# A change to a kernel

A Trainium2 kernel in raw Bass. Each change is traced through the code before it is run; then its result is given, and at the end why.

## The inputs

From the reference program:

~~~python
D_MODEL = 1024
BATCH = 1
SEQ = 128
DEPTH = 1
DEC_BATCH = 1
DEC_SEQ = 512
PAST_LEN = 128
GRID_W = 64
N_FOURIER_GROUPS = 4
FOURIER_GROUP_DIM = 128
D_FOURIER = N_FOURIER_GROUPS * FOURIER_GROUP_DIM
RWKV_HEAD_DIM = 64
D_RWKV = D_MODEL
N_RWKV_HEADS = D_RWKV // RWKV_HEAD_DIM
LORA_W = 64
LORA_A = 64
LORA_G = 128
N_DIR = 2
SHORT_CONV = 3
GN_EPS = 64e-5
N_EXPERTS = 16
CAPACITY_FACTOR = 2
D_EXPERT = 2048
LN_EPS = 1e-5
DEEPNORM_ALPHA = (2.0 * DEPTH) ** 0.25
DEEPNORM_BETA = (8.0 * DEPTH) ** -0.25
IN_WIDTHS = (D_FOURIER, 3 * D_RWKV, N_DIR * LORA_W, N_DIR * LORA_A, LORA_G, D_MODEL, D_MODEL)
D_IN = sum(IN_WIDTHS)
SPLIT_POINTS = tuple(sum(IN_WIDTHS[:i + 1]) for i in range(len(IN_WIDTHS) - 1))
kernel_name = "fnet_rwkv7_ec_moe_diffusion_step"
_drawn_inputs = setup_inputs
def setup_inputs(seed: int = 0) -> dict:
    key = jax.random.key(seed)
    ks = iter(jax.random.split(key, 40))
    nrm = lambda shape, s: jax.random.normal(next(ks), shape, jnp.float32) * s
    D, R, H, N, E, L = D_MODEL, D_RWKV, N_RWKV_HEADS, RWKV_HEAD_DIM, N_EXPERTS, DEPTH
    conv_center = jnp.zeros((SHORT_CONV, 1), jnp.float32).at[SHORT_CONV // 2].set(1.0)
    return {
        "x_prompt": nrm((BATCH, SEQ, D), 1.0),
        "x_sample": nrm((DEC_BATCH, DEC_SEQ, D), 1.0),
        "state_fwd": nrm((DEC_BATCH, L, H, N, N), 0.5),
        "state_bwd": nrm((DEC_BATCH, L, H, N, N), 0.5),
        "c": nrm((DEC_BATCH, D), 1.0),
        "c_ctx": nrm((D,), 1.0),
        "w_ada": nrm((L, D, 6 * D), 0.5 * D ** -0.5),
        "b_ada": nrm((L, 6 * D), 0.02),
        "w_in": nrm((L, D, D_IN), D ** -0.5),
        "conv_w": conv_center + nrm((L, SHORT_CONV, 3 * R), 0.2),
        "w_decay0": jax.random.uniform(next(ks), (L, N_DIR, R), jnp.float32, -6.0, -1.0),
        "w_decay_up": nrm((L, N_DIR, LORA_W, R), 0.1 * LORA_W ** -0.5),
        "a0": nrm((L, N_DIR, R), 0.1),
        "a_up": nrm((L, N_DIR, LORA_A, R), 0.1 * LORA_A ** -0.5),
        "g_up": nrm((L, LORA_G, R), LORA_G ** -0.5),
        "k_k": 0.85 + nrm((L, R), 0.05),
        "k_a": 1.0 + nrm((L, R), 0.05),
        "r_k": nrm((L, H, N), 0.1),
        "gn_g": 1.0 + nrm((L, R), 0.05),
        "gn_b": nrm((L, R), 0.02),
        "w_fo": nrm((L, D_FOURIER, D), D_FOURIER ** -0.5),
        "w_ro": nrm((L, R, D), R ** -0.5),
        "w_out": nrm((L, D, D), DEEPNORM_BETA * D ** -0.5),
        "ln1_g": 1.0 + nrm((L, D), 0.05),
        "ln1_b": nrm((L, D), 0.02),
        "w_router": nrm((L, D, E), D ** -0.5),
        "w_e1": nrm((L, E, D, D_EXPERT), D ** -0.5),
        "w_e3": nrm((L, E, D, D_EXPERT), D ** -0.5),
        "w_e2": nrm((L, E, D_EXPERT, D), DEEPNORM_BETA * D_EXPERT ** -0.5),
        "ln2_g": 1.0 + nrm((L, D), 0.05),
        "ln2_b": nrm((L, D), 0.02),
    }
def setup_inputs(seed=0):
    import zlib
    import numpy as np
    out = dict(_drawn_inputs(seed))
    spreads = {}
    factors = {'state_fwd': 8.0,
     'state_bwd': 8.0,
     'w_decay_up': 7.616,
     'gn_g': 27.6,
     'gn_b': 64.0,
     'ln1_b': 2.833,
     'ln2_b': 2.772}
    for name, (base, spread) in spreads.items():
        noise = np.random.default_rng([zlib.crc32(name.encode()), seed]).standard_normal(out[name].shape)
        drawn = base * np.exp(spread * noise) if base else spread * noise
        out[name] = __import__('jax').numpy.asarray(drawn.astype(out[name].dtype))
    for name, factor in factors.items():
        out[name] = (out[name] * factor).astype(out[name].dtype)
    return out
~~~

## The kernel

This version passes the check below. Parts that the changes do not touch are left out, as marked.

~~~python
from contextlib import ExitStack
import numpy as np
import concourse.bass as bass
from concourse import mybir
F32, F32R, BF16 = mybir.dt.float32, mybir.dt.float32r, mybir.dt.bfloat16
ALU = mybir.AluOpType
ACT = mybir.ActivationFunctionType
P = 128
DM = 1024
KD = DM // P
LAT, CTX = 512, 128
TOK = LAT + CTX
NT = TOK // P
CT = NT - 1
HD = 64
# ... lines 16 to 18 left out
NE = 16
DE = 2048
CAP_L, CAP_C = 2 * LAT // NE, 2 * CTX // NE
CAP = CAP_L + CAP_C
FQ = 4
FW = DE // FQ
LEVELS = 7
DECAY = float(np.exp(-0.5))
ALPHA = float(2.0 ** 0.25)
# ... lines 28 to 57 left out
    c["iota_slot"] = np.tile(np.arange(1, CAP + 1, dtype=np.float32), (P, 1))
# ... lines 59 to 61 left out
def front_phase(nc, d, ident, x, hT, lora):
    CW, CP, NR = 256, 4, 6
    RW = CP * CW
    NL = 3 * P
    with ExitStack() as ctx:
        sb = lambda n, s: ctx.enter_context(nc.sbuf_tensor(n, s, F32))
        sem = lambda n: ctx.enter_context(nc.semaphore(n))
# ... lines 69 to 71 left out
        bias, mod = sb("b_ada_sb", [P, NR, CW]), sb("mod_sb", [P, NR, CW])
# ... lines 73 to 78 left out
        wide = [ctx.enter_context(nc.psum_tensor(f"ps_in{j}", [P, 1024], F32)) for j in range(4)]
# ... lines 80 to 83 left out
        s_mtr, s_mt, s_out = sem("s_modT_tr"), sem("s_modT"), sem("s_mod_out")
        s_w, s_dft = sem("s_w_first"), sem("s_dft")
        s_tr, s_ht = sem("s_x_tr"), [sem("s_hT_dve"), sem("s_hT_act")]
# ... lines 87 to 168 left out
            def turn_x(k):
                if k >= 3:
                    pe.wait_ge(s_ht[(k - 3) % 2], (k - 3) // 2 + 1)
                for t in range(NT):
                    if k == 0:
                        pe.wait_ge(s_x[t], 16)
                    last = pe.transpose(wide[k % 3][:, t * P:(t + 1) * P], x[:, t, k * P:(k + 1) * P], ident[:, :])
                last.then_inc(s_tr, 1)
# ... lines 177 to 257 left out
def scan_phase(nc, d, ident, hT, lora, spare):
    NG, NPROB = NT, 4
    ORDER = [0, 3, 1, 2, 4]
    POS = {g: n for n, g in enumerate(ORDER)}
    GROUPS, CHUNKS, BANKS = ((0, 2), (2, 4), (4, 5)), (slice(0, 4, 3), slice(1, 3, 1), slice(4, 5, 1)), ((0, 1), (2, 3), (4, 5))
# ... lines 263 to 267 left out
    HALVES = (slice(0, HD), slice(HD, P))
# ... lines 269 to 275 left out
    with ExitStack() as ctx:
        sb = lambda n, s, dt=F32: ctx.enter_context(nc.sbuf_tensor(n, s, dt))
        sem = lambda n: ctx.enter_context(nc.semaphore(n))
# ... lines 279 to 287 left out
        sg = [sb(f"sg{n}", [P, TOK]) for n in range(2)]
        rate = [sb(f"rate{n}", [P, TOK]) for n in range(2)]
        G, e1, e2 = sb("G_T", [P, TOK]), sb("e1_T", [P, TOK]), sb("e2_T", [P, TOK])
        AR = [[sb(f"AR{m}{n}", [P, NT, 2, P]) for n in range(2)] for m in range(2)]
        K = [sb(f"K{n}", [P, TOK]) for n in range(2)]
        B = [sb(f"B{n}", [P, TOK]) for n in range(2)]
# ... lines 294 to 298 left out
        TT, M = [spare[:, n * NG * NPROB * P:(n + 1) * NG * NPROB * P].rearrange("p (g q n) -> p g q n", g=NG, q=NPROB)
# ... lines 300 to 304 left out
        S = [[sb(f"S{m}{n}", [P, P]) for n in range(2)] for m in range(2)]
# ... lines 306 to 320 left out
        s_turn, s_kk, s_pe_turn = sem("s_turn"), sem("s_kk"), sem("s_pe_turn")
# ... lines 322 to 334 left out
        s_mu, s_yc, s_ysq, s_g, s_gs, s_var, s_vare, s_std, s_yg, s_ygo = (
            sem("s_mean_mm"), sem("s_y_centred"), sem("s_y_sq"), sem("s_g_mm"), sem("s_g_sb"), sem("s_var_mm"),
            sem("s_var_eps"), sem("s_std"), sem("s_yg"), sem("s_yg_out"))
        block = ctx.enter_context(nc.Block())
        rows = [("conv_w", 0, 0, 72), ("w_decay0", 1, 0, 16), ("a0", 1, 16, 16), ("k_k", 1, 32, 8), ("k_a", 1, 40, 8),
                ("r_k", 1, 48, 8), ("gn_g", 1, 56, 8), ("gn_b", 1, 64, 8)]
# ... lines 341 to 581 left out
        def _(pe):
# ... lines 583 to 710 left out
            def part(i, m, n, kind):
                at, k = i * 2 * NT + 2 * CHAIN.index(n), CHAIN.index(n) - 1
                for dr in range(2):
# ... lines 714 to 716 left out
                    if kind == "X":
                        if c != CT:
                            pe.wait_ge(s_sp, i * 2 * CT + 2 * n + dr + 1)
                        for h in range(2):
                            cs = slice(h * HD, (h + 1) * HD)
                            last = pe.matmul(X[:, cs], NRR[:, p0 + h, 0, :], Vt[m][:, c, cs], start=(c == CT or h == 0), stop=(c == CT),
                                             skip_group_check=True)
# ... lines 724 to 726 left out
                    if kind == "U":
                        pe.wait_ge(s_xs, at + dr + 1)
                        for h in range(2):
                            cs = slice(h * HD, (h + 1) * HD)
# ... lines 731 to 736 left out
            def output(m, c):
                Y = F[0][:, c * P:(c + 1) * P]
                for dr in range(2):
                    for h in range(2):
                        p, cs = NPROB * POS[c] + 2 * dr + h, slice(h * HD, (h + 1) * HD)
                        pe.matmul(Y[cs, :], U(dr, c)[:, cs], NRR[:, p, 2, :], start=(dr == 0), stop=False, skip_group_check=True)
                        last = pe.matmul(Y[cs, :], Vt[m][:, c, cs], NRR[:, p, 1, :], start=False, stop=(c == CT and dr == 1),
                                         skip_group_check=True)
                if c != CT:
                    for dr in range(2):
                        last = pe.matmul(Y, Sp(dr, c), AR[m][dr][:, c, 1, :], start=False, stop=(dr == 1), skip_group_check=True)
                return last
            def body(i, m, first, last):
# ... lines 750 to 789 left out
                for dr in range(2):
                    last_ = pe.transpose(bank(5)[:, dr * P:(dr + 1) * P], Sctx[dr][:, :], ident[:, :])
# ... lines 792 to 799 left out
        def _(v):
# ... lines 801 to 839 left out
            def operands(i, m, dr, which):
                for n in which:
                    e = (e1, e2)[(3 * dr + n) % 2]
                    v.wait_ge(s_e, 6 * i + 3 * dr + n + 1)
                    if n == 0:
                        ins = v.tensor_tensor(AR[m][dr][:, :, 1, :], chunks(r), chunks(e), ALU.mult)
                    elif n == 1:
                        ins = v.scalar_tensor_tensor(AR[m][dr][:, :, 0, :], chunks(kk), -1.0, chunks(e), ALU.mult, ALU.mult)
                    else:
                        v.tensor_tensor(K[dr][:, :], K[dr][:, :], e[:, :], ALU.mult)
                        ins = v.tensor_tensor(B[dr][:, :], rate[dr][:, :], e[:, :], ALU.mult)
# ... lines 851 to 853 left out
            def front(n, i, m):
                if n in (J_R, J_K, J_V):
# ... lines 856 to 865 left out
                    for c0, c1 in wide:
                        ins = v.scalar_tensor_tensor(dst[:, c0:c1 - 1], ps[:, c0 + 1:c1], cur[m][:, C_CONV2 + n:C_CONV2 + n + 1],
# ... lines 868 to 914 left out
            def masks(i, n):
                g = ORDER[n]
                for dr in range(2):
                    for h in range(2):
                        p = NPROB * n + 2 * dr + h
                        src = b_pair(p)
# ... lines 921 to 926 left out
            def state(i, m, n):
                for dr in range(2):
# ... lines 929 to 931 left out
                    for h in range(2):
                        hs = slice(h * HD, (h + 1) * HD)
                        src, e = b_chain(dr, c)[hs, 2 * P + h * HD:2 * P + (h + 1) * HD], eT[m][hs, dr, 0, c:c + 1]
                        if c == CT:
                            ins = v.tensor_scalar(Sctx[dr][hs, hs], src, e, None, ALU.mult)
# ... lines 937 to 943 left out
            def body(i, m, first, last):
# ... lines 945 to 950 left out
                for rd in range(TOP):
                    for b in range(NGR):
# ... lines 953 to 955 left out
                        if rd < TOP - 1:
                            v.wait_ge(s_dtt, i * NS + n + 1)
                            if rd < TOP - 2:
                                v.tensor_tensor(wide_of(TD, b), wide_of(TD, b), ps_of(b_z(b), b), ALU.add).then_inc(s_tt, 1)
                            else:
                                for hs in HALVES:
                                    ins = v.tensor_tensor(TT[hs, CHUNKS[b], :, hs], wide_of(TD, b)[hs], ps_of(b_z(b), b)[hs], ALU.add)
                                ins.then_inc(s_tt, 1)
                            v.wait_ge(s_dt, i * ND + n + 1)
                            v.tensor_tensor(wide_of(T, b), wide_of(T, b), ps_of(b_dt(b), b), ALU.add).then_inc(s_t, 1)
# ... lines 966 to 972 left out
def merge_phase(nc, d, ident, hT, x1, h2, affT, posT):
    G1, SH2, SC2 = 2 * DM, 3 * DM, 4 * DM
    with ExitStack() as ctx:
        sb = lambda n, s: ctx.enter_context(nc.sbuf_tensor(n, s, F32))
        sem = lambda n: ctx.enter_context(nc.semaphore(n))
# ... lines 978 to 994 left out
        s_w, s_wo, s_vec, s_x = [sem("s_w_merge0"), sem("s_w_merge1")], sem("s_w_out"), sem("s_vec"), sem("s_x_again")
# ... lines 996 to 1006 left out
        def _(sp):
            def load(i, j):
                for n, (src, col) in enumerate(w_src):
                    sp.dma_start(w[j][n][:, :, :], src[:, :, bass.ds(col + (2 * i + j) * P, P)]).then_inc(s_w[j], 16)
# ... lines 1011 to 1016 left out
            for t in range(NT):
                src = d["x_sample"][0, t * P:(t + 1) * P, :] if t < CT else d["x_prompt"][0]
                sp.dma_start(x1[:, t, :], src).then_inc(s_x, 16)
            for j in range(2):
                for dst, col in ((g1b, G1), (sc2, SC2), (sh2, SH2)):
                    sp.dma_start(dst[j][:, :], d["mod"][j:j + 1, col:col + DM].to_broadcast([P, DM])).then_inc(s_vec, 16)
            sp.dma_start(lng[:, :], d["ln1_g"].to_broadcast([P, DM])).then_inc(s_vec, 16)
            sp.dma_start(lnb[:, :], d["ln1_b"].to_broadcast([P, DM])).then_inc(s_vec, 16)
# ... lines 1025 to 1028 left out
            for t in range(NT):
                sp.wait_ge(s_h2, t + 1)
                sp.dma_start(d["x1"][t * P:(t + 1) * P, :], x1[:, t, :]).then_inc(s_x1, 16)
                sp.dma_start(d["h2"][t * P:(t + 1) * P, :], h2[:, t, :]).then_inc(s_x1, 16)
            sp.wait_ge(s_x1, 2 * 16 * NT)
        @block.scalar
        def _(act):
            with act.Fori(0, KD // 2) as i:
                for j in range(2):
                    act.wait_ge(s_mt, 2 * i + j + 1)
                    for n in range(2):
                        act.wait_ge(s_mm, 8 * i + 4 * j + n + 1)
                        act.activation(gate[n][:, :], F[n][:, 0:TOK], ACT.Sigmoid).then_inc(s_gate, 1)
# ... lines 1042 to 1044 left out
            for t in range(NT):
# ... lines 1046 to 1048 left out
                act.activation(h2T[t % 2][:, :, :], F[t % 2][:, :].rearrange("p (k n) -> p k n", k=KD), ACT.Copy).then_inc(s_h2s, 1)
# ... lines 1050 to 1054 left out
        def _(pe):
            with pe.Fori(0, KD // 2) as i:
                for j in range(2):
                    pe.wait_ge(s_w[j], 64 * i + 64)
# ... lines 1059 to 1097 left out
        def _(v):
            v.sem_inc(s_mt, 1)
            with v.Fori(0, KD // 2) as i:
                for j in range(2):
# ... lines 1102 to 1106 left out
                    v.tensor_tensor(mT[:, bass.ds(2 * i + j, 1), :].rearrange("p a n -> p (a n)"), gate[0][:, :], gate[1][:, :],
                                    ALU.add).then_inc(s_mt, 1)
            v.wait_ge(s_vec, 16 * 8)
            v.wait_ge(s_x, 16 * NT)
            for j in range(2):
                v.tensor_scalar(sc2[j][:, :], sc2[j][:, :], 1.0, None, ALU.add)
            for t in range(NT):
                j = t // CT
                y = h2[:, t, :]
# ... lines 1116 to 1118 left out
                v.scalar_tensor_tensor(x1[:, t, :], x1[:, t, :], ALPHA, y, ALU.mult, ALU.add)
# ... lines 1120 to 1125 left out
                v.tensor_scalar(mv[:, 2:3], mv[:, 1:2], LN_EPS, None, ALU.add).then_inc(s_st, 1)
# ... lines 1127 to 1129 left out
                v.tensor_scalar(x1[:, t, :], x1[:, t, :], mv[:, 0:1], mv[:, 3:4], ALU.subtract, ALU.mult)
# ... lines 1131 to 1133 left out
                v.tensor_tensor(x1[:, t, :], x1[:, t, :], lnb[:, :], ALU.add)
# ... lines 1135 to 1137 left out
                v.tensor_tensor(y, y, sh2[j][:, :], ALU.add).then_inc(s_h2, 1)
            for t in range(NT):
                if t == 0:
                    v.wait_ge(s_lg, NT)
                v.tensor_reduce(sm[:, 2:3], F[2][:, t * NE:(t + 1) * NE], mybir.AxisListType.X, ALU.max)
                v.drain()
                v.tensor_scalar(sm[:, 0:1], sm[:, 2:3], -1.0, None, ALU.mult).then_inc(s_mx, 1)
                v.wait_ge(s_ex, t + 1)
                v.reciprocal(sm[:, 3:4], sm[:, 1:2])
                v.drain()
                v.tensor_scalar(affT[:, t, 0:NE], affT[:, t, 0:NE], sm[:, 3:4], None, ALU.mult)
            v.drain().then_inc(s_af, 1)
            v.wait_ge(s_at, 1)
            v.memset(ones[:, :], 1.0)
            v.tensor_copy(work[:, :], F[3][0:NE, 0:TOK])
            v.drain()
            for c0, c1, cap in ((0, LAT, CAP_L), (LAT, TOK, CAP_C)):
                for _ in range(cap // 8):
                    v.max(top8[:, :], work[:, c0:c1])
                    v.drain()
                    v.match_replace(work[:, c0:c1], top8[:, :], work[:, c0:c1], -1.0)
                    v.drain()
            v.tensor_scalar(mask[:, :], work[:, :], 0.0, None, ALU.is_lt)
            v.drain()
            for c0, c1 in ((0, LAT), (LAT, TOK)):
                v.tensor_tensor_scan(pos[:, c0:c1], ones[:, c0:c1], mask[:, c0:c1], float(CAP_L if c0 else 0), ALU.mult, ALU.add)
            v.drain()
            v.tensor_tensor(pos[:, :], pos[:, :], mask[:, :], ALU.mult).then_inc(s_pos, 1)
            v.wait_ge(s_pt, 1)
# ... lines 1167 to 1245 stand in the diff
            sp.wait_ge(s_ln2, 32)
            for j in range(2):
# ... lines 1248 to 1304 stand in the diff
                if not last:
# ... lines 1306 to 1314 stand in the diff
        def _(pe):
            def slots(n):
                pe.wait_ge(s_sel, n + 1)
# ... lines 1318 to 1325 stand in the diff
                if h == 0:
                    pe.wait_ge(s_xg[j], 16 * n + 16)
                if m == 0:
                    pe.wait_ge(s_ids, n + 1)
                else:
                    pe.wait_ge(s_xt, 4 * n + m)
# ... lines 1332 to 1460 stand in the diff
    with ExitStack() as ctx:
        sb = lambda n, s, dt=F32: ctx.enter_context(nc.sbuf_tensor(n, s, dt))
        sem = lambda n: ctx.enter_context(nc.semaphore(n))
        x = sb("x_summed", [P, NT, DM])
        stats, mv = sb("ln2_stats", [P, NT, 2, 6]), sb("ln2_mv", [P, NT, 4])
        s_x = [sem(f"s_x_summed{t}") for t in range(NT)]
        s_st, s_sd, s_rs, s_sc = sem("s_ln2_var"), sem("s_ln2_std"), sem("s_ln2_root"), sem("s_ln2_scaled")
        s_fin, s_out = [sem(f"s_final{t}") for t in range(NT)], sem("s_final_out")
        block = ctx.enter_context(nc.Block())
        @block.sync
        def _(sp):
            for t in range(NT):
                sp.dma_start(x[:, t, :], d["x1"][t * P:(t + 1) * P, :]).then_inc(s_x[t], 16)
            for t in (0, 2, 1, 4, 3):
                sp.wait_ge(s_fin[t], 1)
                dst = d["y_sample"][0, t * P:(t + 1) * P, :] if t < CT else d["y_prompt"][0]
                sp.dma_start(dst, x[:, t, :]).then_inc(s_out, 16)
            sp.wait_ge(s_out, 16 * NT)
        @block.scalar
        def _(act):
            for t in range(NT):
                act.wait_ge(s_st, t + 1)
                act.activation(mv[:, t, 2:3], mv[:, t, 2:3], ACT.Sqrt).then_inc(s_sd, 1)
                if t in ASIDE:
                    act.wait_ge(s_rs, t + 1)
                    act.activation(x[:, t, :], x[:, t, :], ACT.Copy, scale=mv[:, t, 3:4]).then_inc(s_sc, 1)
        @block.gpsimd
        def _(g_):
            for n, t in enumerate(ASIDE):
                g_.wait_ge(s_sc, n + 1)
                g_.tensor_tensor(x[:, t, :], x[:, t, :], lnb[:, :], ALU.add).then_inc(s_fin[t], 1)
        @block.vector
        def _(v):
            for t in range(NT):
# ... lines 1495 to 1500 left out
                v.tensor_scalar(mv[:, t, 2:3], mv[:, t, 1:2], EPS, None, ALU.add).then_inc(s_st, 1)
                v.scalar_tensor_tensor(x[:, t, :], x[:, t, :], mv[:, t, 0:1], lng[:, :], ALU.subtract, ALU.mult)
# ... lines 1503 to 1505 left out
                if t not in ASIDE:
                    v.scalar_tensor_tensor(x[:, t, :], x[:, t, :], mv[:, t, 3:4], lnb[:, :], ALU.mult, ALU.add).then_inc(s_fin[t], 1)
def layer(nc, d):
    sb = lambda ctx, n, s: ctx.enter_context(nc.sbuf_tensor(n, s, F32))
    with ExitStack() as whole:
        ident = sb(whole, "ident_sb", [P, P])
        h_both = sb(whole, "h_both", [P, KD * TOK])
        hT = h_both[:, :].rearrange("p (k t) -> p k t", k=KD)
        h2 = h_both[:, :].rearrange("p (t n) -> p t n", t=NT)
        affT, posT = sb(whole, "affT", [P, NT, NE]), sb(whole, "posT", [P, NT, NE])
        with ExitStack() as mixer:
            x1 = sb(mixer, "x1", [P, NT, DM])
            with ExitStack() as lo:
                lora = [sb(lo, f"lora{n}", [P, TOK]) for n in range(3)]
                first = nc.free_semaphores[0]
                front_phase(nc, d, ident, x1, hT, lora)
                nc.sync.sem_clear(range(first, nc.free_semaphores[0]))
                scan_phase(nc, d, ident, hT, lora, x1[:, :, :].rearrange("p t n -> p (t n)"))
            merge_phase(nc, d, ident, hT, x1, h2, affT, posT)
        with ExitStack() as late:
            ln2 = [sb(late, f"x_gathered{j}", [P, DM]) for j in range(2)]
# ... lines 1527 to 1533 left out
def kernel(**inputs):
# ... lines 1535 to 1542 left out
    for name, shape in OUTPUTS:
        d[name] = nc.dram_tensor(f"out_{name}", shape, F32, kind="ExternalOutput").ap()
    d["mod"] = nc.dram_tensor("mod_scratch", (2, 6 * DM), F32).ap()
# ... lines 1546 to 1548 left out
    d["h2"] = nc.dram_tensor("h2_scratch", (TOK, DM), F32).ap()
# ... lines 1550 to 1552 left out
~~~

## The check

Each version is built for the chip and then run in the instruction-level simulator with its race detector on. The run must end, and the outputs must be finite and agree with the reference within bounds. A version can fail by a data race, a semaphore race, a deadlock, NaN or inf, wrong values, a read of memory that it has not written, or a refusal by the build. The simulator fills memory that was never written with NaN and refuses most reads of bytes that still belong to an earlier tile.

## Change 1, to the kernel above

~~~diff
--- before.py
+++ after.py
@@ -1167,79 +1167,90 @@
             v.tensor_copy(posT[:, :, 0:NE], F[2][:, 512:512 + NT * NE].rearrange("p (t e) -> p t e", t=NT))
 def expert_phase(nc, d, ident, affT, posT, spare):
     G2 = 5 * DM
-    NST, FK, NR = 2 * FQ, FW // P, NE // 2
+    NR, HF, KQ = NE // 2, 2, 4
+    FH, FK = DE // HF, DE // HF // P
+    NBUF, STEP, ROUND = 8, 6, 24
     W1, W3, W2 = range(3)
+    A, B = slice(0, CAP_L), slice(CAP_L, CAP)
+    GRP = [slice(32 * g, 32 * g + CAP_C) for g in range(4)]
+    UP, DOWN = slice(HD, P), slice(0, HD)
     with ExitStack() as ctx:
         sb = lambda n, s, dt=F32: ctx.enter_context(nc.sbuf_tensor(n, s, dt))
         sem = lambda n: ctx.enter_context(nc.semaphore(n))
-        pair = lambda n, s: [sb(f"{n}_{x}", s, F32R) for x in ("hi", "lo")]
-        shape = [[P, KD, FW], [P, KD, FW], [P, FK, DM]]
-        with ExitStack() as landing:
-            raw = [[landing.enter_context(nc.sbuf_tensor(f"w{n}_raw{j}", sh, F32)) for j in range(2)] for n, sh in zip((1, 3, 2), shape)]
-        low_of = [[sb(f"w{n}_lo{j}", sh, F32R) for j in range(2)] for n, sh in zip((1, 3, 2), shape)]
-        high_of = [sb(f"w{n}_hi", sh, F32R) for n, sh in zip((1, 3, 2), shape)]
+        raw = [sb(f"w_piece{b}", [P, KQ, DM]) for b in range(NBUF)]
         iota, tokid = sb("iota_slot_sb", [P, CAP]), sb("tok_id_sb", [P, NT])
         cur, colv = sb("slot_cur", [P, NT, 2]), sb("gate_tok", [P, NT, 2, 2])
         sel_l, sel_c = sb("sel_lat", [P, CT, 2, CAP_L]), sb("sel_ctx", [P, 2, CAP_C])
-        xT = [pair(f"xT{j}", [P, KD, CAP]) for j in range(2)]
+        xT = [sb(f"xT{j}", [P, KD, CAP]) for j in range(2)]
         slot_tok = [sb(f"slot_tok{j}", [CAP, 1], mybir.dt.uint32) for j in range(2)]
+        row = [sb(f"row_out{j}", [CAP, 1], mybir.dt.uint32) for j in range(2)]
         xg = [t[0:CAP, :] for t in spare]
-        gt = [sb(f"gate_slot{j}", [CAP, 2]) for j in range(2)]
-        gN = sb("gate_slot_next", [CAP, 2])
-        hs = [sb(f"hidden{j}", [CAP, FW]) for j in range(2)]
-        hT = pair("hiddenT", [P, FK, CAP])
-        ye = [sb(f"ye{j}", [CAP, DM + 2]) for j in range(2)]
+        gt, gN = [[sb(f"{n}{j}", [CAP, 2]) for j in range(2)] for n in ("gate_slot", "gate_slot_next")]
         g2row = sb("gate2_slot", [CAP, DM])
-        row = [sb(f"row_out{j}", [CAP, 1], mybir.dt.uint32) for j in range(2)]
-        psH = [ctx.enter_context(nc.psum_tensor(f"ps_h{j}", [P, 1024], F32)) for j in range(2)]
-        psY = ctx.enter_context(nc.psum_tensor("ps_y", [P, 1024], F32))
-        psT = ctx.enter_context(nc.psum_tensor("ps_t", [P, 512], F32))
+        sg, sgB = sb("sigmoid_lat", [P, FH]), sb("sigmoid_ctx", [P, 512])
+        hid, hidB = sb("hidden_lat", [CAP_L, FH]), sb("hidden_ctx", [HD, 512])
+        hT = sb("hiddenT", [P, FK, CAP])
+        ye = [sb(f"ye{j}", [CAP, DM]) for j in range(2)]
+        psA = ctx.enter_context(nc.psum_tensor("ps_h_lat", [P, FH], F32))
+        psB = ctx.enter_context(nc.psum_tensor("ps_h_ctx", [P, 512], F32))
+        psT = ctx.enter_context(nc.psum_tensor("ps_t", [P, 1024], F32))
+        psY = ctx.enter_context(nc.psum_tensor("ps_y_lat", [P, 512], F32))
+        psYB = ctx.enter_context(nc.psum_tensor("ps_y_ctx", [P, 512], F32))
         psG = ctx.enter_context(nc.psum_tensor("ps_gather", [P, 512], F32))
-        s_raw = [[sem(f"s_w{n}_landed{j}") for j in range(2)] for n in (1, 3, 2)]
-        s_hi, s_lo = [[sem(f"s_w{n}_{x}") for n in (1, 3, 2)] for x in ("hi", "split")]
-        s_used = [sem("s_w1_used"), sem("s_w3_used"), sem("s_w2_used")]
+        s_raw, s_used = [sem(f"s_piece{b}") for b in range(NBUF)], sem("s_pieces_used")
         s_cst, s_turn, s_fetch, s_g2 = sem("s_moe_const"), sem("s_load_turn"), sem("s_fetch_turn"), sem("s_gate2")
         s_sel, s_id, s_ids, s_xtr, s_xt = sem("s_sel"), sem("s_slot_mm"), sem("s_slot_tok"), sem("s_x_turned"), sem("s_xT")
         s_xg = [sem("s_x_gathered0"), sem("s_x_gathered1")]
-        s_sg, s_hh, s_tr, s_hth, s_ht, s_ye = (sem("s_sigmoid"), sem("s_hidden"), sem("s_hidden_tr"),
-                                               sem("s_hiddenT_hi"), sem("s_hiddenT"), sem("s_ye"))
+        s_sg, s_hh, s_tr, s_ht = sem("s_sigmoid"), sem("s_hidden"), sem("s_hidden_tr"), sem("s_hiddenT")
+        s_yc, s_ye, s_pe_turn = sem("s_y_copied"), sem("s_ye"), sem("s_pe_turn2")
         s_out, s_ln2 = [sem("s_ye_out0"), sem("s_ye_out1")], sem("s_ln2_vec")
         block = ctx.enter_context(nc.Block())
         views = [d["w_e1"][0].rearrange("e (k p) f -> p e k f", p=P), d["w_e3"][0].rearrange("e (k p) f -> p e k f", p=P),
                  d["w_e2"][0].rearrange("e (f p) n -> p e f n", p=P)]
         KH = KD // 2
+        at_zero = lambda i: isinstance(i, int) and i == 0
+        tfv = psT[:, :].rearrange("p (b n) -> p b n", b=2)[:, :, 0:FK // 2 * CAP].rearrange("p b (f c) -> p b f c", c=CAP)
         def rounds(eng, body):
             body(0, True, False)
             with eng.Fori(1, NR - 1) as i:
                 body(i, False, False)
             body(NR - 1, False, True)
+        def landed(eng, i, p):
+            b = p % NBUF
+            eng.wait_ge(s_raw[b], 16 * (3 * i + p // NBUF + 1 - (b in (4, 5))))
+        def consumed(eng, i, p):
+            early = isinstance(i, int) and ROUND * i + p < 4
+            eng.wait_ge(s_used, ROUND * i + p + (1 if early else -1))
         @block.sync
         def _(sp):
-            sp.dma_start(iota[:, :], d["iota_slot"]).then_inc(s_cst, 16)
-            sp.dma_start(tokid[:, :], d["tok_id"]).then_inc(s_cst, 16)
-            for j, (r0, r1) in enumerate(((0, CAP_L), (CAP_L, CAP))):
-                sp.dma_start(g2row[r0:r1, :], d["mod"][j:j + 1, G2:G2 + DM].to_broadcast([r1 - r0, DM])).then_inc(s_g2, 16)
-            def load(w, i, s):
-                e = bass.ds(2 * i + s // FQ, 1)
-                q = s % FQ
-                src = views[w][:, e, :, q * FW:(q + 1) * FW] if w != W2 else views[w][:, e, q * FK:(q + 1) * FK, :]
-                sp.dma_start(raw[w][s % 2][:, :, :], src.rearrange("p a k f -> p (a k) f")).then_inc(s_raw[w][s % 2], 16)
+            def load(i, p):
+                s, n = divmod(p, STEP)
+                if n < 4:
+                    e, hf, w = 2 * i + s // 2, s % 2, (W1, W3)[n % 2]
+                    src = views[w][:, bass.ds(e, 1), n // 2 * KQ:(n // 2 + 1) * KQ, hf * FH:(hf + 1) * FH]
+                else:
+                    e, hf = (2 * i - 1, 1) if s == 0 else (2 * i + (s - 1) // 2, (s - 1) % 2)
+                    f0 = hf * FK + (n - 4) * KQ
+                    src = views[W2][:, bass.ds(e, 1), f0:f0 + KQ, :]
+                sp.dma_start(raw[p % NBUF][:, :, :], src.rearrange("p a k f -> p (a k) f")).then_inc(s_raw[p % NBUF], 16)
+            def consts():
+                sp.dma_start(iota[:, :], d["iota_slot"]).then_inc(s_cst, 16)
+                sp.dma_start(tokid[:, :], d["tok_id"]).then_inc(s_cst, 16)
+                for j, rows in enumerate((A, B)):
+                    sp.dma_start(g2row[rows, :], d["mod"][j:j + 1, G2:G2 + DM].to_broadcast([rows.stop - rows.start, DM])).then_inc(s_g2, 16)
             def body(i, first, last):
-                for s in range(NST):
-                    if not (last and s >= NST - 2):
-                        for w in (W1, W3):
-                            sp.wait_ge(s_used[w], NST * i + s + 1)
-                            load(w, i + (s + 2) // NST, (s + 2) % NST)
-                    if not (first and s == 0) and not (last and s == NST - 1):
-                        sp.wait_ge(s_used[W2], NST * i + s)
+                for p in range(ROUND):
+                    if first and p in (4, 5):
+                        continue
+                    if not first or p >= NBUF:
+                        consumed(sp, i, p - NBUF)
                         sp.sem_inc(s_turn, 1)
-                        load(W2, i + (s + 1) // NST, (s + 1) % NST)
-            for s in range(2):
-                load(W1, 0, s)
-                load(W3, 0, s)
-            for s in range(2):
-                load(W2, 0, s)
+                    load(i, p)
+            consts()
             rounds(sp, body)
+            for p in (4, 5):
+                consumed(sp, NR, p - NBUF)
+                load(NR, p)
             sp.wait_ge(s_xt, 4 * NR)
             for t, name in zip(spare, ("ln2_g", "ln2_b")):
                 sp.dma_start(t[:, :], d[name].to_broadcast([P, DM])).then_inc(s_ln2, 16)
@@ -1248,57 +1259,56 @@
                 sp.wait_ge(s_out[j], 16 * NR)
         @block.scalar
         def _(act):
-            def high(w, i, s):
-                act.wait_ge(s_raw[w][s % 2], 16 * (NST // 2 * i + s // 2) + 16)
-                if not (isinstance(i, int) and NST * i + s == 0):
-                    act.wait_ge(s_used[w], NST * i + s)
-                act.activation(high_of[w][:, :, :], raw[w][s % 2][:, :, :], ACT.Copy).then_inc(s_hi[w], 1)
-            def gated(i, j):
-                act.wait_ge(s_used[W2], NST * i + (j + 1) * FQ)
-                if not (isinstance(i, int) and i == 0):
+            def turned_h(i, s):
+                act.wait_ge(s_tr, 4 * i + s + 1)
+                act.activation(hT[:, :, :].rearrange("p (b f) c -> p b f c", b=2), tfv, ACT.Copy).then_inc(s_ht, 1)
+            def sigmoid(i, s):
+                consumed(act, i, STEP * s + 3)
+                act.activation(sg[UP, :], psA[UP, :], ACT.Sigmoid)
+                for g in (2, 3):
+                    ins = act.activation(sgB[GRP[g], :], psB[GRP[g], :], ACT.Sigmoid)
+                ins.then_inc(s_sg, 1)
+            def copied(i, j):
+                if j == 1 and isinstance(i, int) and i == NR - 1:
+                    act.wait_ge(s_used, ROUND * NR)
+                else:
+                    consumed(act, i, (2 * j + 3) * STEP - 1)
+                if not at_zero(i):
                     act.wait_ge(s_out[j], 16 * i)
-                act.activation(ye[j][:, DM:DM + 2], gt[j][:, :], ACT.Copy)
-                act.activation(ye[j][:, 0:DM], psY[0:CAP, :], ACT.Copy, scale=gt[j][:, 0:1]).then_inc(s_ye, 1)
+                act.activation(ye[j][A, 0:512], psY[DOWN, :], ACT.Copy)
+                act.activation(ye[j][A, 512:DM], psY[UP, :], ACT.Copy)
+                for g in range(4):
+                    ins = act.activation(ye[j][B, g * 256:(g + 1) * 256], psYB[GRP[g], 0:256], ACT.Copy)
+                ins.then_inc(s_yc, 1)
             def body(i, first, last):
-                for s in range(NST):
-                    more = not (last and s == NST - 1)
-                    if more:
-                        high(W1, i, s + 1)
-                    act.wait_ge(s_used[W3], NST * i + s + 1)
-                    act.wait_ge(s_tr, NST * i + s + 1)
-                    act.activation(hs[s % 2][:, :], psH[s % 2][0:CAP, 0:FW], ACT.Sigmoid).then_inc(s_sg, 1)
-                    if more:
-                        high(W3, i, s + 1)
+                for s in range(4):
+                    if s:
+                        turned_h(i, s - 1)
+                    elif not first:
+                        turned_h(i - 1, 3)
+                    sigmoid(i, s)
                     if s == 0 and not first:
-                        gated(i - 1, 1)
-                    if s == FQ:
-                        gated(i, 0)
-                    high(W2, i, s)
-                    act.wait_ge(s_tr, NST * i + s + 3)
-                    act.activation(hT[0][:, :, :], psT[:, 0:FK * CAP].rearrange("p (f c) -> p f c", c=CAP), ACT.Copy).then_inc(s_hth, 1)
-            high(W1, 0, 0)
-            high(W3, 0, 0)
+                        copied(i - 1, 1)
+                    if s == 2:
+                        copied(i, 0)
             rounds(act, body)
-            gated(NR - 1, 1)
+            turned_h(NR - 1, 3)
+            copied(NR - 1, 1)
         @block.gpsimd
         def _(g_):
             def fetch(n):
                 g_.wait_ge(s_ids, n + 1)
                 g_.sem_inc(s_fetch, 1)
                 for j in range(2):
-                    g_.indirect_dma_start(out=xg[j][:, :], out_offset=None, in_=d["h2"],
+                    g_.indirect_dma_start(out=xg[j], out_offset=None, in_=d["h2"],
                                           in_offset=bass.IndirectOffsetOnAxis(ap=slot_tok[j][:, 0:1], axis=0)).then_inc(s_xg[j], 16)
             def add_rows(i, j):
-                g_.wait_ge(s_ye, 2 * i + j + 2)
-                g_.sem_inc(s_fetch, 1)
-                g_.tensor_copy(row[j][:, :], ye[j][:, DM + 1:DM + 2])
-                g_.tensor_tensor(ye[j][:, 0:DM], ye[j][:, 0:DM], g2row[:, :], ALU.mult)
-                g_.drain()
-                if j == 1 or not (isinstance(i, int) and i == 0):
+                g_.wait_ge(s_ye, 2 * i + j + 1)
+                if j == 1 or not at_zero(i):
                     g_.wait_ge(s_out[1 - j], 16 * i + 16 * j)
                 g_.sem_inc(s_fetch, 1)
                 g_.indirect_dma_start(out=d["x1"], out_offset=bass.IndirectOffsetOnAxis(ap=row[j][:, 0:1], axis=0),
-                                      in_=ye[j][:, 0:DM], in_offset=None, compute_op=ALU.add).then_inc(s_out[j], 16)
+                                      in_=ye[j][:, :], in_offset=None, compute_op=ALU.add).then_inc(s_out[j], 16)
             def body(i, first, last):
                 if not first:
                     add_rows(i - 1, 1)
@@ -1306,9 +1316,6 @@
                     fetch(i + 1)
                 add_rows(i, 0)
             fetch(0)
-            g_.wait_ge(s_g2, 32)
-            g_.tensor_scalar(g2row[:, :], g2row[:, :], 1.0 / ALPHA, None, ALU.mult)
-            g_.drain()
             rounds(g_, body)
             add_rows(NR - 1, 1)
         @block.tensor
@@ -1318,8 +1325,8 @@
                 for j in range(2):
                     o = KH * CAP + 2 * j
                     for t in range(CT):
-                        pe.matmul(psG[0:CAP_L, o:o + 2], sel_l[:, t, j, :], colv[:, t, j, :], start=(t == 0), stop=(t == CT - 1))
-                    last = pe.matmul(psG[CAP_L:CAP, o:o + 2], sel_c[:, j, :], colv[:, CT, j, :], start=True, stop=True)
+                        pe.matmul(psG[A, o:o + 2], sel_l[:, t, j, :], colv[:, t, j, :], start=(t == 0), stop=(t == CT - 1))
+                    last = pe.matmul(psG[B, o:o + 2], sel_c[:, j, :], colv[:, CT, j, :], start=True, stop=True)
                 last.then_inc(s_id, 1)
             def turn_x(n, m):
                 j, h = m // 2, m % 2
@@ -1332,129 +1339,153 @@
                 for k in range(KH):
                     last = pe.transpose(psG[:, k * CAP:(k + 1) * CAP], xg[j][:, (h * KH + k) * P:(h * KH + k + 1) * P], ident[0:CAP, 0:CAP])
                 last.then_inc(s_xtr, 1)
-            def split_product(out, x, w, k, ks, first, last_):
-                pe.matmul(out, x[0][:, k, :], w[0][:, k, ks], start=first, stop=False, skip_group_check=True)
-                pe.matmul(out, x[0][:, k, :], w[1][:, k, ks], start=False, stop=False, skip_group_check=True)
-                return pe.matmul(out, x[1][:, k, :], w[0][:, k, ks], start=False, stop=last_, skip_group_check=True)
-            def hidden(w, i, s):
-                pe.wait_ge(s_lo[w], NST * i + s + 1)
-                if w == W1:
-                    pe.wait_ge(s_hh, NST * i + s + 1)
-                    if s == 0:
-                        pe.wait_ge(s_xt, 4 * i + 2)
-                    if s == FQ:
-                        pe.wait_ge(s_xt, 4 * i + 4)
-                out = psH[s % 2][0:CAP, 0:FW] if w == W1 else psH[s % 2][0:CAP, FW:2 * FW]
-                for k in range(KD):
-                    last = split_product(out, xT[s // FQ], (high_of[w], low_of[w][s % 2][:, :, :]), k, slice(0, FW), k == 0, k == KD - 1)
-                last.then_inc(s_used[w], 1)
+            def hidden(i, s, kh):
+                p, x = STEP * s + 2 * kh, xT[s // 2]
+                if kh == 0:
+                    if s % 2 == 0:
+                        pe.wait_ge(s_xt, 4 * i + s + 2)
+                    if s or not at_zero(i):
+                        pe.wait_ge(s_hh, 4 * i + s)
+                landed(pe, i, p)
+                landed(pe, i, p + 1)
+                pe.sem_inc(s_pe_turn, 1)
+                w1, w3 = raw[p % NBUF], raw[(p + 1) % NBUF]
+                for q in range(KQ):
+                    k = KQ * kh + q
+                    for c in range(2):
+                        cs = slice(c * 512, (c + 1) * 512)
+                        for rows, w in ((DOWN, w3), (UP, w1)):
+                            pe.matmul(psA[rows, cs], x[:, k, A], w[:, q, cs], start=(k == 0), stop=(k == KD - 1))
+                for q in range(KQ):
+                    k = KQ * kh + q
+                    for g in range(4):
+                        w, c = (w3, w1)[g // 2], g % 2
+                        last = pe.matmul(psB[GRP[g], :], x[:, k, B], w[:, q, c * 512:(c + 1) * 512], start=(k == 0), stop=(k == KD - 1))
+                last.then_inc(s_used, 2)
             def turn(i, s):
-                pe.wait_ge(s_hh, NST * i + s + 3)
-                pe.wait_ge(s_ht, NST * i + s + 1)
+                pe.wait_ge(s_hh, 4 * i + s + 1)
+                pe.sem_inc(s_pe_turn, 1)
                 for f in range(FK):
-                    last = pe.transpose(psT[:, f * CAP:(f + 1) * CAP], hs[s % 2][:, f * P:(f + 1) * P], ident[0:CAP, 0:CAP])
+                    pe.transpose(tfv[:, f // 4, f % 4, A], hid[:, f * P:(f + 1) * P], ident[0:CAP_L, 0:CAP_L])
+                for f in range(FK):
+                    rows = GRP[f // 4]
+                    last = pe.transpose(tfv[:, f // 4, f % 4, B], hidB[rows, f % 4 * P:(f % 4 + 1) * P], ident[rows, rows])
                 last.then_inc(s_tr, 1)
             def output(i, s):
-                pe.wait_ge(s_ht, NST * i + s + 2)
-                pe.wait_ge(s_lo[W2], NST * i + s + 1)
-                if s % FQ == 0:
-                    pe.wait_ge(s_ye, 2 * i + s // FQ + 1)
-                for f in range(FK):
-                    for n in range(2):
-                        last = split_product(psY[0:CAP, n * 512:(n + 1) * 512], hT, (high_of[W2], low_of[W2][s % 2][:, :, :]), f, slice(n * 512, (n + 1) * 512),
-                                             s % FQ == 0 and f == 0, s % FQ == FQ - 1 and f == FK - 1)
-                last.then_inc(s_used[W2], 1)
+                p = STEP * (s + 1) + 4
+                hf, n = s % 2, 2 * i + s // 2
+                pe.wait_ge(s_ht, 4 * i + s + 1)
+                if hf == 0 and (s or not at_zero(i)):
+                    pe.wait_ge(s_yc, n)
+                for a in range(2):
+                    if s == 3:
+                        landed(pe, i + 1, p - ROUND + a)
+                    else:
+                        landed(pe, i, p + a)
+                    pe.sem_inc(s_pe_turn, 1)
+                    w = raw[(p + a) % NBUF]
+                    for q in range(KQ):
+                        f = KQ * a + q
+                        first, last_ = hf == 0 and f == 0, hf == 1 and f == FK - 1
+                        for c, rows in enumerate((DOWN, UP)):
+                            pe.matmul(psY[rows, :], hT[:, f, A], w[:, q, c * 512:(c + 1) * 512], start=first, stop=last_)
+                    for q in range(KQ):
+                        f = KQ * a + q
+                        first, last_ = hf == 0 and f == 0, hf == 1 and f == FK - 1
+                        for g in range(4):
+                            last = pe.matmul(psYB[GRP[g], 0:256], hT[:, f, B], w[:, q, g * 256:(g + 1) * 256], start=first, stop=last_)
+                    last.then_inc(s_used, 1)
             def body(i, first, last):
-                for s in range(NST):
-                    before = (i, s - 1) if s else None if first else (i - 1, NST - 1)
-                    hidden(W1, i, s)
-                    if before:
-                        turn(*before)
-                    hidden(W3, i, s)
-                    if s == FQ and not last:
-                        slots(i + 1)
+                for s in range(4):
+                    prev = (i, s - 1) if s else None if first else (i - 1, 3)
+                    hidden(i, s, 0)
+                    if prev:
+                        turn(*prev)
                     if s < 2:
                         turn_x(i, 2 + s)
-                    if s >= NST - 2 and not last:
-                        turn_x(i + 1, s - NST + 2)
-                    if before:
-                        output(*before)
+                    if s == 2 and not last:
+                        slots(i + 1)
+                    if s == 3 and not last:
+                        turn_x(i + 1, 0)
+                    hidden(i, s, 1)
+                    if s == 3 and not last:
+                        turn_x(i + 1, 1)
+                    if prev:
+                        output(*prev)
             slots(0)
             for m in range(2):
                 turn_x(0, m)
             rounds(pe, body)
-            turn(NR - 1, NST - 1)
-            output(NR - 1, NST - 1)
+            turn(NR - 1, 3)
+            output(NR - 1, 3)
         @block.vector
         def _(v):
-            def low(w, i, s):
-                v.wait_ge(s_hi[w], NST * i + s + 1)
-                v.tensor_tensor(low_of[w][s % 2][:, :, :], raw[w][s % 2][:, :, :], high_of[w][:, :, :], ALU.subtract).then_inc(s_lo[w], 1)
             def select(n):
                 v.tensor_copy(cur[:, :, :], posT[:, :, bass.ds(2 * n, 2)])
                 v.tensor_copy(colv[:, :, :, 0], affT[:, :, bass.ds(2 * n, 2)])
                 v.drain()
                 v.tensor_tensor(sel_l[:, :, :, :].rearrange("p t e c -> p (t e) c"),
-                                iota[:, 0:CAP_L].unsqueeze(1).broadcast_to([P, 2 * CT, CAP_L]),
+                                iota[:, A].unsqueeze(1).broadcast_to([P, 2 * CT, CAP_L]),
                                 cur[:, 0:CT, :].rearrange("p t e -> p (t e)").unsqueeze(2).broadcast_to([P, 2 * CT, CAP_L]), ALU.is_equal)
-                v.tensor_tensor(sel_c[:, :, :], iota[:, CAP_L:CAP].unsqueeze(1).broadcast_to([P, 2, CAP_C]),
+                v.tensor_tensor(sel_c[:, :, :], iota[:, B].unsqueeze(1).broadcast_to([P, 2, CAP_C]),
                                 cur[:, CT, :].unsqueeze(2).broadcast_to([P, 2, CAP_C]), ALU.is_equal).then_inc(s_sel, 1)
             def chosen(n):
                 v.wait_ge(s_id, n + 1)
                 ids = [psG[0:CAP, KH * CAP + 2 * j:KH * CAP + 2 * j + 2] for j in range(2)]
-                if not isinstance(n, int) or n > 0:
-                    v.wait_ge(s_ye, 2 * n)
-                v.tensor_copy(slot_tok[0][:, :], ids[0][:, 1:2])
-                v.tensor_copy(slot_tok[1][:, :], ids[1][:, 1:2])
-                v.tensor_copy(gt[0][:, :], ids[0])
-                v.tensor_copy(gN[:, :], ids[1]).then_inc(s_ids, 1)
+                for j in range(2):
+                    v.tensor_copy(slot_tok[j][:, :], ids[j][:, 1:2])
+                    ins = v.tensor_copy(gN[j][:, :], ids[j])
+                ins.then_inc(s_ids, 1)
             def turned(n, m):
                 j, h = m // 2, m % 2
                 v.wait_ge(s_xtr, 4 * n + m + 1)
-                ks, src = slice(h * KH, (h + 1) * KH), psG[:, 0:KH * CAP].rearrange("p (k c) -> p k c", c=CAP)
-                v.tensor_copy(xT[j][0][:, ks, :], src)
-                v.drain()
-                v.tensor_tensor(xT[j][1][:, ks, :], src, xT[j][0][:, ks, :], ALU.subtract).then_inc(s_xt, 1)
+                v.tensor_copy(xT[j][:, h * KH:(h + 1) * KH, :], psG[:, 0:KH * CAP].rearrange("p (k c) -> p k c", c=CAP)).then_inc(s_xt, 1)
+            def gate_up(i, s):
+                v.wait_ge(s_sg, 4 * i + s + 1)
+                v.tensor_tensor(hid[:, :], sg[UP, :], psA[UP, :], ALU.mult)
+                for c in range(2):
+                    v.tensor_tensor(hidB[GRP[c], :], sgB[GRP[2 + c], :], psB[GRP[2 + c], :], ALU.mult)
+                v.drain()
+                v.tensor_tensor(hid[:, :], hid[:, :], psA[DOWN, :], ALU.mult)
+                for c in range(2):
+                    ins = v.tensor_tensor(hidB[GRP[c], :], hidB[GRP[c], :], psB[GRP[c], :], ALU.mult)
+                ins.then_inc(s_hh, 1)
+            def gated(i, j):
+                v.wait_ge(s_yc, 2 * i + j + 1)
+                v.tensor_copy(row[j][:, :], gt[j][:, 1:2])
+                v.scalar_tensor_tensor(ye[j][:, :], ye[j][:, :], gt[j][:, 0:1], g2row[:, :], ALU.mult, ALU.mult).then_inc(s_ye, 1)
             def body(i, first, last):
-                for s in range(NST):
-                    more = not (last and s == NST - 1)
-                    if more:
-                        low(W1, i, s + 1)
-                    if s == 2:
-                        v.wait_ge(s_ye, 2 * i + 1)
-                        v.tensor_copy(gt[1][:, :], gN[:, :])
-                    if s == FQ - 1 and not last:
-                        select(i + 1)
-                    v.wait_ge(s_sg, NST * i + s + 1)
-                    v.tensor_tensor(hs[s % 2][:, :], hs[s % 2][:, :], psH[s % 2][0:CAP, 0:FW], ALU.mult)
-                    v.drain()
-                    v.tensor_tensor(hs[s % 2][:, :], hs[s % 2][:, :], psH[s % 2][0:CAP, FW:2 * FW], ALU.mult).then_inc(s_hh, 1)
-                    if more:
-                        low(W3, i, s + 1)
-                    if s == FQ and not last:
-                        chosen(i + 1)
+                for s in range(4):
                     if s < 2:
                         turned(i, 2 + s)
-                    if s >= NST - 2 and not last:
-                        turned(i + 1, s - NST + 2)
-                    low(W2, i, s)
-                    v.wait_ge(s_hth, NST * i + s + 1)
-                    v.tensor_tensor(hT[1][:, :, :], psT[:, 0:FK * CAP].rearrange("p (f c) -> p f c", c=CAP), hT[0][:, :, :],
-                                    ALU.subtract).then_inc(s_ht, 1)
+                    if s == 1:
+                        v.drain()
+                        for j in range(2):
+                            v.tensor_copy(gt[j][:, :], gN[j][:, :])
+                        if not last:
+                            select(i + 1)
+                    if s == 2 and not last:
+                        chosen(i + 1)
+                    if s == 3 and not last:
+                        turned(i + 1, 0)
+                    gate_up(i, s)
+                    if s == 3 and not last:
+                        turned(i + 1, 1)
+                    if s == 0 and not first:
+                        gated(i - 1, 1)
+                    if s == 2:
+                        gated(i, 0)
             v.wait_ge(s_cst, 32)
             for j in range(2):
                 v.tensor_copy(colv[:, :, j, 1], tokid[:, :])
-            v.sem_inc(s_hh, 2)
-            v.sem_inc(s_tr, 2)
-            v.sem_inc(s_ht, 1)
-            v.sem_inc(s_ye, 1)
             select(0)
             chosen(0)
+            v.wait_ge(s_g2, 32)
+            v.tensor_scalar(g2row[:, :], g2row[:, :], 1.0 / ALPHA, None, ALU.mult)
             for m in range(2):
                 turned(0, m)
-            low(W1, 0, 0)
-            low(W3, 0, 0)
             rounds(v, body)
+            gated(NR - 1, 1)
 def combine_phase(nc, d, lng, lnb):
     EPS = LN_EPS / (ALPHA * ALPHA)
     ASIDE = (1, 3)
~~~

### Trace

1. Inventory, in diff order.
- Constants: FH=1024, FK=8, NBUF=8, STEP=6, ROUND=24, NR=8, A=0:64, B=64:80, GRP[g]=32g:32g+16.
- Buffers: eight F32 `raw` pieces [P,4,1024] replace the landing/hi/lo sets. New `sg`, `sgB`, `hid`, `hidB`, F32 `hT`, `xT`, `gN[2]`. `ye` loses two columns.
- PSUM: psA (2 banks), psB, psT (2), psY, psYB, psG.
- Semaphores: `s_raw[8]`, one `s_used`, `s_yc`, `s_pe_turn`; the hi/lo ones go.
- sync: `load`, `consumed`. scalar: `turned_h`, `sigmoid`, `copied`. gpsimd: row copy and g2 scaling removed. tensor: `hidden`, `turn`, `output`. vector: `gate_up`, `gated`, pre-increments removed.

2. Space. Pieces take 8×16=128 KiB. h_both 20, spare 8, ye 8, xT 5, g2row/sg/hid 4 each, sgB/hidB 2 each, hT 2.5, sel_l 2, plus roughly 2 of small tiles: about 192 KiB of 208. PSUM: 2+1+2+1+1+1=8 banks exactly. Both fit.

3. Do the loads match the reads? Round i, p=6s+n: n=0,1 are W1,W3 of K half 0, n=2,3 of half 1. `hidden` takes `w1, w3 = raw[p % NBUF], raw[(p + 1) % NBUF]` with p=6s+2kh, which agrees. W2 at s=1 is expert 2i, half 0; s=2 half 1; s=3 expert 2i+1, half 0; s=0 expert 2i-1, half 1. `output(i,s)` reads p=6(s+1)+4: 10, 16, 22, 28. For s=3, 28%8=4 equals the buffer of (i+1,4). Agreed. Merging `(a k)` over a sliced k was already done for W2.

4. `landed`: three loads per buffer per round; buffers 4 and 5 lose one in round 0. p=12, i=0: 16×(0+1+1-1)=16, the first load. output(0,3): landed(1,4)=48, loads p=12, p=20, then (1,4). Last: landed(8,4)=384; loads 2+21+1=24, so 384. Exact. A buffer is reloaded only after consumption, so two loads never share a count.

5. `consumed`: PE order is 0-3 in step 0, then 6,7,8,9,10,11, and so on. Piece 3 gives 4 (early). Piece 9: wait 8, actual 4+4=8. Piece 11: 10. (1,3): 24+2=26; round 1 starts at 22, plus 4. Indices 4 and 5 in round 0, asked by p=12,13, wait 3 and 4; reached after hidden(0,0,1), and no earlier load exists there. sp's tail: consumed(8,-4)=187, piece 188 completed at 188. `copied(7,1)` uses 192; total 192-2+2=192. `copied(i,1)`, p=29, waits 24i+28, reached by output(i,3) in round i+1 (24i+22+4+2). All met.

6. `then_inc(s_used, 2)` on a matmul: is it legal? The Trainium skill's overview page says compute semaphores go by 1. DMA increments carry an immediate amount in the same call, and every wait compares with >=. The printed lines show no refusal for 2; a small doubt stays.

7. PSUM reuse of psA/psB. hidden(i,s,0) waits `s_hh, 4 * i + s`, the previous gate_up, which followed s_sg. The scalar and vector reads are therefore over. `sg` overwrite: sigmoid(i,s) waits for hidden(i,s,1), which follows that same s_hh wait. Closed.

8. `turn(i,s)` no longer waits s_ht. Can it overwrite psT under turned_h(i,s-1)? output(i,s-1) waited `s_ht, 4 * i + s` earlier on PE, before turn(i,s). Closed. `hT`: turned_h(i,s) waits s_tr of turn(i,s), issued after output(i,s-1); the tensor page states that matmuls complete in program order. `hid`: gate_up(i,s) follows hidden(i,s,1), which follows turn(i,s-1). Closed.

9. psY/psYB. output with hf=0 waits `s_yc, n`: s=2, i=0 waits 1, copied(0,0); (1,0) waits 2, copied(0,1), done by scalar in round 1 after sigmoid(1,0), while output(1,0) comes at s=1. No cycle. `ye`: copied waits s_out[j]≥16i, gated waits s_yc, the scatter waits s_ye.

10. Accumulation flags. psA's two halves of a bank are open together, each with start at k=0; psB and psYB hold four groups in one bank. The PSUM page makes a zero region bank × quadrants, and DOWN/UP and the GRP rows never share a quadrant. These calls lack `skip_group_check=True`, which the scan uses. There, however, the second column half of a latent X group opens with start=False and shares quadrants. Here every group opens and closes properly in its own quadrant. The check's granularity is not printed, so a doubt remains.

11. Row tiles: hidB transposes use rows 0:16 for f<4 and 32:48 for f≥4. Two row tiles of one tiling mode writing one bank × quadrant, with no wait or drain between, would collide. `tfv[:, f // 4, ...]` sends them to bank 0 and bank 1 respectively, so they do not meet. `ident[rows, rows]` is an identity block at the same base partition. Outputs at 96 are valid column tiles by the tensor page.

12. Operands. gate_up has one SBUF and one PSUM input each time, at equal start partitions (64/64, 96/96, 0/0, 32/32). No two SBUF inputs differ in quadrant. gated's ye, gt and g2row all start at 0. A drain separates the two hid products.

13. psG and gather. slots(i+1) at s=2 waits s_sel, sent after turned(i,3). turn_x(i+1,0) waits s_ids. fetch(i+1) waits s_ids, which follows turned(i,3), so xg is free. Old slot_tok reads are over because PE waited s_xg. turned(i+1,0) writes xT[0] after gate_up(i,2); hidden(i,1) is over. turned(i,2) writes xT[1] after gate_up(i-1,3). Closed.

14. gN/gt: chosen(i+1) writes gN at s=2, after the gt copy at s=1. gt is overwritten in round i+1 at s=1, after gated(i,1) at s=0. chosen(0) precedes the first gt copy, with a drain. The removed `s_ye` wait guarded gt, which chosen no longer writes. `row` is rewritten only after s_yc, itself behind s_out[j].

15. Progress at s=3. PE: hidden(3,0), turn(2) on s_hh=4i+3, turn_x(i+1,0) on s_ids, hidden(3,1), turn_x(i+1,1) on s_xt=4i+5. Vector: turned(i+1,0), gate_up(i,3), turned(i+1,1). chosen(i+1) sits before gate_up(i,2), and its slots sit before hidden(2,1). fetch(i+1) needs only s_ye=2i, given by gated(i-1,1) at s=0. No cycle. Removed initial increments match the re-based waits and `at_zero` guards.

16. g2row is scaled on vector after s_g2=32, before gated. The scatter order is s_out[1-j]≥16i+16j: (0,1) waits 16, (1,0) waits 16, each the preceding add. The final ln2 load waits s_xt=32, all turns.

17. Values: sigmoid(w1·x)·(w1·x)·(w3·x), then W2, gate and g2/ALPHA, all F32. hidB chunk f//4, column f%4 matches hidden column 128f.

18. The riskiest new access is psT overwritten by turn, closed by `pe.wait_ge(s_ht, 4 * i + s + 1)` in the preceding output. Residual doubts: the increment of 2 and the open groups without the skip flag. A pass is forecast.

Verdict before the run: it passes the check (chance of passing: 77 in 100).

### Result

The version passed the check. It also gave the right result on a Trainium2 chip.

## Why change 1 passed

A near version failed with a data race:

~~~text
RaceCondition: Single-core race (core 0)
WRITE(gate_slot1) without proper synchronization with prior op READ(gate_slot1) which is DVE instruction #1349, but this WRITE is only synchronized with DVE instructions through #1348.
Prior Instruction I-12202 : DVE TensorCopy wait:S[s_y_copied]>=R[DVE_tmp_12199] out=[dt.uint32@row_out1_set:[[1, 80], [1, 1]]] in=[dt.float32@gate_slot1_set+1:[[2, 80], [1, 1]]] 
Current Instruction I-12209 : DVE TensorCopy out=[dt.float32@gate_slot1_set:[[2, 80], [1, 2]]] in=[dt.float32@gate_slot_next1_set:[[2, 80], [1, 2]]] 
~~~

From that version to this one:

~~~diff
--- before.py
+++ after.py
@@ -1270,5 +1270,8 @@
                 ins.then_inc(s_sg, 1)
             def copied(i, j):
-                consumed(act, i, (2 * j + 3) * STEP - 1)
+                if j == 1 and isinstance(i, int) and i == NR - 1:
+                    act.wait_ge(s_used, ROUND * NR)
+                else:
+                    consumed(act, i, (2 * j + 3) * STEP - 1)
                 if not at_zero(i):
                     act.wait_ge(s_out[j], 16 * i)
@@ -1457,4 +1460,5 @@
                         turned(i, 2 + s)
                     if s == 1:
+                        v.drain()
                         for j in range(2):
                             v.tensor_copy(gt[j][:, :], gN[j][:, :])
~~~

The easiest place to break is the double use of `gt[1]` on the Vector queue. At `s == 0`, `gated(i-1,1)` reads it in `v.tensor_copy(row[j][:, :], gt[j][:, 1:2])` and again as the scalar of `scalar_tensor_tensor`. At `s == 1`, after `turned(i,3)`, `v.tensor_copy(gt[j][:, :], gN[j][:, :])` overwrites it. The engine is the same, but program order alone did not satisfy the checker.

The near version lacked the `v.drain()` before that copy. It also differed in `copied`, whose last call would have waited for `s_used` at 24×7+28 = 196 when only 192 pieces are counted; that is a wait never met, not the race reported here. The message names the pair: I-12202, the read of `gate_slot1` into `row_out1` (#1349), and I-12209, the write from `gate_slot_next1`, ordered only through #1348. Number 1348 is likely the last product of `gate_up(i,0)`: PE waits for its `s_hh` in `turn(i,0)`, and `turned(i,3)` then waits for `s_xtr` from PE. That chain covers everything up to `gate_up`, but not the two reads in `gated` that follow it.

With the drain, both reads end before the write. That this same-engine read followed by a write, both on the Vector queue, needs an explicit order comes from the message. The Vector page measures only stale reads after a write, so harm on a chip from the near version is not run.

The trace in hindsight. The forecast was right. Step 14 met the deciding place but closed it with queue order: "gt is overwritten in round i+1 at s=1, after gated(i,1) at s=0". The order of issue is true; what closes the pair is the `v.drain()` at `s == 1`, which the step cites only for `chosen(0)`.

Step 15 is false in "fetch(i+1) needs only s_ye=2i". `fetch(i+1)` itself waits for `s_ids` at i+2, and `add_rows(i-1,1)` before it also waits for `s_out[0]` at 16i. No cycle follows, because `chosen(i+1)` gives `s_ids` at `s == 2`.

The result settles the doubts of steps 6 and 10: the increment of 2 and the open groups without `skip_group_check` were accepted.

To carry over. When a buffer's readers and its next writer sit on the Vector queue, look for a drain or a wait that covers the last read, not merely an earlier instruction; being later in the queue did not satisfy the race detector here.
